# A change to a kernel

A Trainium2 kernel in Tile. Each change is traced through the code before it is run; then its result is given, and at the end why.

## The inputs

From the reference program:

~~~python
D_MODEL = 1024
BATCH = 1
SEQ = 512
DEPTH = 2
CTX_LEN = 256
GRID_W = 64
EPS = 1e-6
ROPE_BASE = 10000.0
Q_BLOCK = 128
f32 = jnp.float32
H_A = 4
DH_A = 64
DV_A = 2 * DH_A
A_W = H_A * DV_A
H_B = 4
DH_B = 128
B_W = H_B * DH_B
GDN_CHUNK = 64
CONV_K = 5
H_C = 8
DH_C = 128
WIN_R = 8
WIN_C = 16
MIX_ODD = H_C * DH_C
MIX_EVEN = A_W + B_W
EVEN_IN = 3 * A_W + 4 * B_W + 4 * H_B
EVEN_CUTS = [A_W, 2 * A_W, 3 * A_W, 3 * A_W + 3 * B_W, 3 * A_W + 4 * B_W]
FF_HIDDEN = ((8 * D_MODEL // 3 + 255) // 256) * 256
N_EVEN = (DEPTH + 1) // 2
N_ODD = DEPTH // 2
N_MIXERS = 3
PLE_DIM = 256
D_FF = 4 * D_MODEL
RMS_EPS = 1e-6
SC_WIDTH = 3
ATTN_HEAD_DIM = 128
ATTN_HEADS_PER_GROUP = D_MODEL // ATTN_HEAD_DIM
DILATED_PATTERNS = ((128, 1), (512, 4), (2048, 16))
N_ATTN_GROUPS = len(DILATED_PATTERNS)
ROPE_THETA = 500000.0
ROPE_DIM = ATTN_HEAD_DIM // 4
D_RNN = 1280
N_LRU_BLOCKS = 10
LRU_BLOCK = D_RNN // N_LRU_BLOCKS
LRU_CONV_WIDTH = 4
LRU_C = 8.0
_drawn_inputs = setup_inputs
def setup_inputs(seed=0):
    out = dict(first_inputs(seed))
    for name, value in second_inputs(seed + 1).items():
        if name != "x":
            out[name + "_2"] = value
    return out
def setup_inputs(seed=0):
    import zlib
    import numpy as np
    out = dict(_drawn_inputs(seed))
    spreads = {}
    factors = {'norm_mix': 7.424,
     'norm_ffn': 4.554,
     'diff_qk_gain': 8.0,
     'diff_lambda': 8.0,
     'diff_subln': 52.936,
     'gdn_norm': 8.0,
     'na_qk_gain': 8.0,
     'na_rpb': 64.0,
     'norm_ple_2': 200.0,
     'norm_mix_2': 7.492,
     'norm_mlp_2': 33.485,
     'p_2': 8.0,
     'attn_w_qkv_2': 3.185,
     'attn_w_o_2': 3.198,
     'ple_w_gate_2': 8.0,
     'ple_w_proj_2': 8.0}
    for name, (base, spread) in spreads.items():
        noise = np.random.default_rng([zlib.crc32(name.encode()), seed]).standard_normal(out[name].shape)
        drawn = base * np.exp(spread * noise) if base else spread * noise
        out[name] = __import__('jax').numpy.asarray(drawn.astype(out[name].dtype))
    for name, factor in factors.items():
        out[name] = (out[name] * factor).astype(out[name].dtype)
    return out
~~~

## The kernel

This version passes the check below. Parts that the changes do not touch are left out, as marked.

~~~python
from contextlib import ExitStack
import concourse.bass as bass
import concourse.tile as tile
from concourse import mybir
from concourse.masks import make_identity
F32 = mybir.dt.float32
FR = mybir.dt.float32r
I32 = mybir.dt.int32
AF = mybir.ActivationFunctionType
ALU = mybir.AluOpType
AX = mybir.AxisListType.X
P = 128
D = 1024
KT = 8
L = 512
C = 256
T = L + C
NTT = T // P
FF = 2816
EPS = 1e-6
LAM_INIT = 0.8 - 0.6
WST = 2
# ... lines 23 to 32 stand in the diff
RSQRT_BITS = 1597463007.0
TWO_PI = 6.283185307179586
PI_A = 6.28125
PI_B = 0.0019340515136718750
PI_C = 1.2556659146e-06
PI_LO = 3.1415925
def blk(w, k0, kt, c0, n):
# ... lines 40 to 43 left out
class Weights:
# ... lines 45 to 52 left out
    def load(self, i):
        b = self.b
        n = sum(kt * m for _, kt, m in self.desc[i][0])
        stage = b.wpool.tile([P, 2048], F32, tag="wst", name="wst", bufs=WST)
        off = 0
        for ap, kt, m in self.desc[i][0]:
            b.nc.sync.dma_start(stage[:, off : off + kt * m].rearrange("p (k n) -> p k n", k=kt), ap)
            off += kt * m
        self.loaded.append((stage, n))
    def split(self, i):
        b = self.b
        nc = b.nc
        stage, n = self.loaded[i]
        self.loaded[i] = None
        desc, raw = self.desc[i]
        if raw:
            ((_, kt, m),) = desc
            self.done.append(stage[:, :n].rearrange("p (k n) -> p k n", k=kt))
            return
        hi = b.wpool.tile([P, 2048], FR, tag="whi", name="whi", bufs=WSP)
        lo = b.wpool.tile([P, 2048], FR, tag="wlo", name="wlo", bufs=WSP)
        nc.scalar.copy(hi[:, :n], stage[:, :n])
        nc.vector.tensor_tensor(lo[:, :n], stage[:, :n], hi.bitcast(F32)[:, :n], ALU.subtract)
        views = []
        off = 0
        for ap, kt, m in desc:
            views.append(
                tuple(t[:, off : off + kt * m].rearrange("p (k n) -> p k n", k=kt) for t in (hi, lo))
            )
            off += kt * m
        self.done.append(views)
    def ahead(self):
        if self.hold:
            return
        while len(self.loaded) < min(len(self.desc), self.pos + WST + 1):
            self.load(len(self.loaded))
        while len(self.done) < min(len(self.desc), self.pos + WSP):
            if self.taken and not self.desc[len(self.done)][1]:
                break
            self.split(len(self.done))
    def get(self):
        self.ahead()
        v = self.done[self.pos]
        self.done[self.pos] = None
        self.pos += 1
        return v
class Builder:
    def __init__(self, ctx, tc, I, out):
        self.tc = tc
        self.nc = nc = tc.nc
        self.I = I
# ... lines 104 to 110 left out
        self.wpool = ctx.enter_context(tc.tile_pool(name="wpool", bufs=2))
        self.keep = ctx.enter_context(tc.tile_pool(name="keep", bufs=1))
# ... lines 113 to 118 left out
        self.ident = self.keep.tile([P, P], F32, name="ident")
# ... lines 120 to 130 left out
        self.steps.append((fn, [(bl, raw) for bl in blocks], lazy))
# ... lines 132 to 167 left out
    def cst(self, name, pack="consts"):
        o, n = OFF[pack][name]
        return self.packs[pack][:, o : o + n]
# ... lines 171 to 173 left out
    def t(self, n=1024):
        return self.tmp.tile([P, 1024], F32, tag="t", name="t", bufs=4)[:, :n]
    def x(self, k, c0, n):
        return self.XT[:, k, c0 : c0 + n] if c0 < L else self.XC[:, k, c0 - L : c0 - L + n]
    def evac(self, dst, src, scale=None):
# ... lines 179 to 188 left out
    def split(self, src, hi, lo):
        self.nc.scalar.copy(hi, src)
        self.nc.vector.tensor_tensor(lo, src, hi.bitcast(F32), ALU.subtract)
    def rsqrt(self, out, ms, scale=None, eps=None, root=None, tag="nw"):
# ... lines 193 to 207 left out
    def product(self, tiles, xh, xl, k0, kt, segs, outs, first=True, last=True):
# ... lines 209 to 219 left out
    def pair(self, tiles, xh, xl, k0=0, kt=KT, outs=None, first=True, last=True):
# ... lines 221 to 225 left out
    def full(self, tiles, xh, xl, k0=0, kt=KT, first=True, last=True):
# ... lines 227 to 251 left out
    def squares(self, k, c0, n, eng=None):
# ... lines 253 to 261 left out
        for c0, n in ((0, L), (L, C)):
# ... lines 263 to 280 left out
        def tile(k):
            t = self.t(n)
            for c0, m in segs:
                v = t[:, c0 : c0 + m]
                g, c = gain(k, c0 > 0), bias(k, c0 > 0)
                if grid and c0 == 0:
                    f = lambda a: a.rearrange("p (r c) -> p c r", c=64)
                    nc.vector.tensor_tensor(
                        v.rearrange("p (c r) -> p c r", r=8), f(self.x(k, c0, m)), f(rb[:, 0:L]), ALU.mult
                    )
                else:
                    nc.vector.tensor_tensor(v, self.x(k, c0, m), rb[:, c0 : c0 + m], ALU.mult)
                nc.scalar.activation(self.hh[:, k, c0 : c0 + m], v, AF.Identity, bias=c, scale=g)
                if k % 2:
                    nc.scalar.activation(v, v, AF.Identity, bias=c, scale=g)
                else:
                    nc.vector.tensor_scalar(v, v, g, c, ALU.mult, ALU.add)
            eng = nc.vector if k % 2 else nc.gpsimd
            eng.tensor_tensor(self.hl[:, k, :], t, self.hh[:, k, :].bitcast(F32), ALU.subtract)
# ... lines 300 to 303 left out
    def open_norm(self, gain):
# ... lines 305 to 307 left out
        self.next.append(self.nh.tile([P, L], F32, name="rb"))
        self.gain = gain
    def feed(self, k):
        nc = self.nc
        self.squares(k, 0, L)
        if self.gain is not None:
            g = self.vec(self.gain[0], self.gain[1] * KT + k)
            hi = self.next[0][:, k, :]
# ... lines 316 to 324 left out
        self.seen = 0
# ... lines 326 to 334 left out
    def later(self, use):
        nc = self.nc
        self.wait.append(use)
# ... lines 338 to 365 left out
        nc.scalar.activation(s, c, AF.Tanh, scale=0.5)
# ... lines 367 to 373 left out
        bufs = {"wst": WST, "whi": WSP, "wlo": WSP}
# ... lines 375 to 395 left out
    def ada_rows(self, v, part):
        nc = self.nc
        l, chunks, r, kk = part
        st, sp = r == kk == 0, r == len(chunks) - 1 and kk == 1
        if st:
            self.adaps = self.pa.tile([P, L], F32, tag="pa", name="pa") if hasattr(self, "pa") else self.ps()[:, 0:L]
        ps = self.adaps
        a = 128 * kk + 32 - 2 * r
        for k in range(4):
            nc.tensor.matmul(
                ps[32 * k : 32 * k + 32, :], self.c2[:, a + 32 * k : a + 32 * k + 32], v[:, k, :],
                start=st, stop=sp,
            )
        if not sp:
            return
        row = self.t(L)
        nc.scalar.copy(row, ps)
        for j in range(4):
            nc.tensor.matmul(
                ps[:, 32 * j : 32 * j + 32], row[:, j * P : (j + 1) * P], self.cst("sel", "fconsts"),
                start=True, stop=True,
            )
        for r, n in enumerate(chunks):
            nc.vector.tensor_tensor(
                self.M[:, l, 4 * n : 4 * n + 4, :],
                ps[:, 0:P].rearrange("p (j r) -> p j r", j=4)[:, :, 2 * r : 2 * r + 2],
                self.vec("ada_b", 48 * l + 4 * n, 4).unsqueeze(2).to_broadcast((P, 4, 2)), ALU.add,
            )
# ... lines 424 to 440 left out
    def mod_norm(self, l, grid=False, first=None):
        G = self.tmp.tile([P, KT, 2], F32, tag="G", name="G")
# ... lines 443 to 447 left out
    def norm_steps(self, l, grid=False, fill=()):
        parts = self.ada_parts(1, fill)
# ... lines 450 to 457 left out
    def open_mod(self, l, side):
        n = L if l else T
        self.enter("nm", nm=(1, None, side))
        parts = [self.nm.tile([P, KT, n + 2], FR, name=m) for m in ("nmh", "nml")]
# ... lines 462 to 464 left out
    def feed_mod(self, k, n):
        nc = self.nc
        hi, lo, _, G = self.feeds
        for z, (c0, m) in enumerate([(0, L)] + ([(L, C)] if n > L else [])):
# ... lines 469 to 475 left out
    def swiglu(self, l):
# ... lines 477 to 481 left out
        if n == T:
            segs, at = [(0, L), (L, C + 2)], [(0, L), (L, T + 2)]
            tokens = lambda a: a[:, 0:T]
            runs = [(lambda a: a[:, 0:L], T), (lambda a: a[:, L:T], T + 1)]
        else:
            segs, at = [(0, C), (C, C + 2)], [(0, C), (L, L + C + 2)]
            tokens = lambda a: a.rearrange("p (s n) -> p s n", n=a.shape[1] // 2)[:, :, 0:C]
            runs = [(tokens, L + C)]
        def product(tile):
            o = self.ps()
            hi, lo, _, _ = self.feeds
            self.product([tile], hi, lo, 0, KT, segs, [[o[:, a:e] for a, e in at]])
            return o
        parts = [(0, 8), (8, 7), (15, 7)]
        for q, (t0, nt) in enumerate(parts):
            def alloc():
                self.uh = self.hid.tile([P, 8, n], FR, tag="uh", name="uh")
                self.ul = self.hid.tile([P, 8, n], FR, tag="ul", name="ul")
            self.step(alloc)
            for i in range(nt):
                def up(v, i=i, start=q == 0 and i == 0):
# ... lines 503 to 542 left out
    def first(self, what):
# ... lines 544 to 550 left out
    def second(self, i):
        I = self.I
# ... lines 553 to 561 left out
        up, dn = I["mlp_w_up_2"][i], I["mlp_w_down_2"][i]
        for q in range(4):
            def alloc():
                self.uh = self.hid.tile([P, 8, L], FR, tag="uh", name="uh")
                self.ul = self.hid.tile([P, 8, L], FR, tag="ul", name="ul")
# ... lines 567 to 678 left out
def even_mixer(b):
# ... lines 680 to 685 left out
    def start():
        b.Y = b.dram.tile([KT, P, T], F32, name="Y")
        b.gate = b.dram.tile([P, NTT, 512], F32, name="gate")
        lv = b.cst("diff_lambda", "reps").rearrange("p (z n) -> p z n", z=4)
        pr = b.dt.tile([P, 2, 64], F32, name="lpr")
# ... lines 691 to 723 left out
    def qk(z):
        def consume(i, ps):
# ... lines 726 to 755 left out
            def turned():
                pt = b.ps()
                for m in range(8):
                    nc.tensor.transpose(pt[:, m * P : (m + 1) * P], o[:, m * P : (m + 1) * P], b.ident)
                dst = b.qkT[z][:, :, 256 * i : 256 * i + 256].rearrange("p h (t n) -> p t h n", t=2)
                src = pt.rearrange("p (t h n) -> p t h n", t=2, h=4)
# ... lines 762 to 776 left out
    scale = 64.0 ** -0.5
# ... lines 778 to 799 left out
    def mixed(u, st):
        e, z, n = st
        nc.vector.scalar_tensor_tensor(e[:, 0, :n], e[:, 1, :n], z[:, 1:2], e[:, 0, :n], ALU.mult, ALU.add)
        pt = b.ds.tile([P, 1024], F32, tag="dpt", name="pt")
# ... lines 804 to 827 left out
    def finished(h):
        pt = b.ds.tile([P, 1024], F32, tag="dpt", name="pt")
# ... lines 830 to 865 left out
        b.pa = b.ds
# ... lines 867 to 891 left out
    def gates2(g):
        pt = b.ps()
        for j in range(NTT):
            nc.tensor.transpose(pt[:, 16 * j : 16 * j + 16], g[0:16, j * P : (j + 1) * P], b.ident[0:16, 0:16])
        gt = pt[:, : 16 * NTT].rearrange("p (t c) -> p t c", c=16)
# ... lines 897 to 902 left out
        nc.scalar.activation(e, e, AF.Exp, scale=-1.0)
# ... lines 904 to 918 left out
    def gates3():
        z = b.la
        pg = b.ps()
# ... lines 922 to 935 left out
    def conv(i, ps):
        xp = b.t(776)
        for c0, n in ((0, 2), (514, 4), (774, 2)):
# ... lines 939 to 948 left out
        else:
            dst = b.t(T)
# ... lines 951 to 953 left out
        def turned():
            pt = b.ps()
            for c in range(NTT):
                nc.tensor.transpose(pt[:, c * P : (c + 1) * P], dst[:, c * P : (c + 1) * P], b.ident)
            b.evac(b.vt[:, :, (i - 8) * P : (i - 7) * P], pt[:, :T].rearrange("p (t n) -> p t n", n=P))
# ... lines 959 to 972 left out
    b.scope_step("gc", gc=(1, None))
    b.scope_step("gs1", pss=(4, SP), gr=(1, None))
    fill = b.ada_parts(0, range(4, 12)) + (b.ada_parts(1, ADA_GDN) if b.two else [])
    b.step(lambda get: delta(b, get, fill), *[b.ada_block(f) for f in fill], raw=True, lazy=True)
# ... lines 977 to 980 left out
    def load():
        b.hh = b.hp.tile([P, 7, T], FR, tag="hh", name="hh")
        b.hl = b.hp.tile([P, 7, T], FR, tag="hl", name="hl")
        for _ in b.last_scan:
            pass
        for k in range(7):
# ... lines 987 to 990 left out
            b.split(y, b.hh[:, k, :], b.hl[:, k, :])
# ... lines 992 to 995 left out
    for k in ((0, 4), (1, 5), (2, 6)):
        def first(v, k=k):
            for j in range(2):
                add(b.full(v[j : j + 1], b.hh, b.hl, 0, 7)[0], k[j])
        b.step(first, tuple(blk(wo, 0, 7, i * P, P) for i in k))
    def last(wl, v):
        tiles = cols(wl)
        for k in (3, 7):
            (o,) = b.full(v[k // 4 : k // 4 + 1], b.hh, b.hl, 0, 7, last=False)
            b.product([tiles[k]], *b.yl, 0, 1, [(0, L), (L, C)], [[o[:, 0:L], o[:, L:T]]], first=False)
# ... lines 1006 to 1010 left out
    b.leave_step("gc")
    b.leave_step("gd")
    b.step(lambda: b.open_mod(0, "left"))
    b.step(last, (blk(wo, 7, 1, 0, D),), tuple(blk(wo, 0, 7, i * P, P) for i in (3, 7)))
    b.leave_step("mo")
    b.leave_step("gs")
    b.step(lambda: delattr(b, "pa"))
    b.step(lambda: b.open_ps("b"))
def delta(b, get, fill):
# ... lines 1020 to 1035 stand in the diff
        H.update(kT=kT, qT=qT)
        st = b.gc.tile([P, 10, NTT], F32, tag="st", name="st", bufs=2)
        ssk, H["ssq"], ik, rk = (st[:, i, :] for i in range(4))
        ktm = b.gr.tile([P, NTT, P], F32, tag="ktm", name="ktm")
        for src, ss in ((kT, ssk), (qT, H["ssq"])):
            for c0, c1 in halves:
                pt = ps1()
                for c in range(c0, c1):
                    nc.tensor.transpose(pt[:, at(c, c0)], src[c], b.ident)
                sq = three(b.t(3 * P))
                nc.scalar.activation(sq, three(pt), AF.Square)
                nc.vector.tensor_reduce(ss[:, c0:c1], sq, AX, ALU.add)
                if src is kT:
                    nc.scalar.copy(ktm[:, c0:c1], three(pt))
            yield
# ... lines 1051 to 1057 stand in the diff
        for d in range(2):
            f = b.gr.tile([P, NTT, P], F32, tag="F", name="F", bufs=2)
# ... lines 1060 to 1069 stand in the diff
                        f[:, c], pg[:, at(c, c0)], AF.Relu, bias=b.G[:, d, c, h : h + 1], scale=-1.0
                    )
                last = three(pg)[:, :, (P - 1) * (1 - d)]
                nc.vector.tensor_tensor(kgs[:, c0:c1], last, b.G[:, d, c0:c1, h], ALU.subtract)
                nc.scalar.activation(gl[:, d, c0:c1], last, AF.Exp)
            nc.scalar.activation(f, f, AF.Exp, scale=-1.0)
            nc.scalar.activation(kgs, kgs, AF.Exp)
# ... lines 1077 to 1181 stand in the diff
        oa = six(b.acc)
        seen = set()
        S = [b.gc.tile([P, P], F32, tag=f"S{d}", name="S") for d in range(2)]
        for s in range(6):
            at_ = [order[d][s] for d in range(2)]
            pa, z, y, t = [None] * 2, [None] * 2, [None] * 2, [None] * 2
            for d, c in enumerate(at_):
                pa[d] = psc()
                if s:
                    nc.tensor.matmul(pa[d][:, 0:P], H["kT"][c], S[d], start=True, stop=True)
                    nc.tensor.matmul(pa[d][:, P : 2 * P], H["qT"][c], S[d], start=True, stop=True)
                    z[d] = b.gc.tile([P, P], F32, tag="zy", name="z", bufs=4)
                    nc.vector.scalar_tensor_tensor(
                        z[d], pa[d][:, 0:P], b.neG[:, d, c, h : h + 1], H["v"][:, c, :], ALU.mult, ALU.add
# ... lines 1196 to 1211 stand in the diff
                nc.tensor.matmul(pc[:, 0:P], H["A"][:, d, c], y[d], start=True, stop=True)
                if s == 0:
                    nc.scalar.copy(S[d], pc[:, P : 2 * P])
                    nc.scalar.activation(oa[:, c], pc[:, 0:P], AF.Copy, scale=-1.0)
                else:
                    if s < 5:
                        nc.vector.scalar_tensor_tensor(
                            S[d], S[d], H["gl"][:, d, c : c + 1], pc[:, P : 2 * P], ALU.mult, ALU.add
                        )
                    nc.vector.tensor_tensor(oa[:, c], t[d], pc[:, 0:P], ALU.subtract)
            seen.update(at_)
            yield
        gt = six(b.t(T))
        nc.sync.dma_start(gt, b.gate[:, :, h * P : (h + 1) * P])
        o = b.acc
        sq = b.t(T)
        nc.scalar.activation(sq, o, AF.Square)
        r = b.tmp.tile([P, 8], F32, tag="rs", name="rs")[:, :NTT]
        nc.vector.tensor_reduce(r, six(sq), AX, ALU.add)
        w_ = b.tmp.tile([P, 8], F32, tag="rs2", name="rs2")[:, :NTT]
# ... lines 1232 to 1238 stand in the diff
        for c0, c1 in halves:
            pt = psc()
            for c in range(c0, c1):
                nc.tensor.transpose(pt[:, at(c, c0)], o[:, c * P : (c + 1) * P], b.ident)
            b.evac(y2[:, c0 * P : c1 * P], pt[:, : 3 * P], b.vec("gdn_norm"))
        if h < 3:
            nc.sync.dma_start(b.Y[4 + h], y2)
        else:
            b.yl = [b.tmp.tile([P, 1024], FR, tag="t", name="yl", bufs=4)[:, :T].unsqueeze(1) for _ in range(2)]
            b.split(y2, b.yl[0][:, 0], b.yl[1][:, 0])
            if b.dbg is not None:
                nc.sync.dma_start(b.dbg[0, 7], y2)
        for r in (h, 4 + h):
            nc.sync.dma_start(b.XT[:, r, :], b.rest[:, r, 0:L])
# ... lines 1253 to 1272 stand in the diff
    w = b.I["odd_w_in"][0]
    wo = b.I["odd_w_out"][0]
    nc = b.nc
    scale = float(P) ** -0.5
    win = [0, 64, 192, 256]
    b.leave_step("ps_b")
    b.scope_step("nps", pa=(1, SP), att=(1, SP))
    b.scope_step("om", hp=(1, None, "right"))
    b.norm_steps(1, True, ADA_NA if b.two else ())
    def start():
# ... lines 1283 to 1287 left out
        nc.vector.tensor_scalar(b.gq, b.vec("na_qk_gain", 0), scale, None, ALU.mult)
    b.step(start)
    flip, unflip = b.cst("flip", "fconsts"), b.cst("unflip", "fconsts")
    kT, qT, V, Vs, B = {}, {}, {}, {}, {}
    def bias(p):
# ... lines 1293 to 1295 left out
        for x in range(8):
            src = bass.AP(tensor=r.tensor, offset=r.offset + (8 * x + 2 * p) * 8 * 63, ap=[[1, 16], [63, 16], [1, 48]])
            nc.scalar.dma_start(al[16 * x : 16 * x + 16], src)
        m = b.cst("namask", "fconsts").rearrange("p (v c) -> p v c", v=3)
        for v in range(3):
            nc.gpsimd.tensor_tensor(
                B[p][:, v].rearrange("p h r c -> p (h r) c"), al[:, :, 16 - 8 * v : 48 - 8 * v],
                m[:, v, :].unsqueeze(1).to_broadcast((P, 16, 32)), ALU.add,
            )
    def columns(view, groups, consume):
        ((wh, wl),) = view
        for t0, nt in groups:
            ps = b.ps()
            for js in ((0, 2), (1, 3)) if nt == 4 else ((0,), (1,)):
                for k in range(KT):
                    for j in js:
                        o = ps[:, 256 * j : 256 * j + 256]
                        at = slice((t0 + j) * P, (t0 + j + 1) * P)
                        nc.tensor.matmul(o, b.hh[:, k, at], wh[:, k, :], start=k == 0, stop=False)
                        nc.tensor.matmul(o, b.hh[:, k, at], wl[:, k, :], start=False, stop=False)
                        nc.tensor.matmul(o, b.hl[:, k, at], wh[:, k, :], start=False, stop=k == KT - 1)
                b.drain()
            consume(t0, nt, ps)
    def normed(ps, nt, dst, perm, gain):
        n = 256 * nt
        x = b.t(n)
        nc.scalar.copy(x, ps[:, :n])
# ... lines 1323 to 1325 left out
        nc.vector.tensor_reduce(r, sq.rearrange("p (g n) -> p g n", n=P), AX, ALU.add)
        b.rsqrt(r, r, 1.0 / P, EPS)
        x3 = x.rearrange("p (g n) -> p g n", n=P)
        nc.vector.tensor_tensor(x3, x3, r.unsqueeze(2).to_broadcast((P, 2 * nt, P)), ALU.mult)
        def turned():
            pt = b.ps()
            for m in range(2 * nt):
                nc.tensor.transpose(pt[:, m * P : (m + 1) * P], x[:, m * P : (m + 1) * P], perm)
            src = pt[:, :n].rearrange("p (t h n) -> p h t n", t=nt, h=2)
            d = lambda h: dst(h).rearrange("p (t n) -> p t n", n=P)
            nc.scalar.activation(d(0), src[:, 0], AF.Copy, scale=gain)
            nc.vector.tensor_scalar(d(1), src[:, 1], gain, None, ALU.mult)
        b.defer(turned)
    ALL = ((0, 4), (4, 2))
    def project(p):
        def kfn(v):
            b.queue += [lambda: None] * (NOP0 if p == 0 else NOP1)
            bias(p)
            kT[p] = b.na.tile([P, 2, T], F32, tag="kT", name="kT", bufs=2)
# ... lines 1345 to 1359 left out
        def qfn(v):
            qT[p] = b.na.tile([P, 2, L], F32, tag="qT", name="qT", bufs=2)
# ... lines 1362 to 1382 left out
    def mixed(e):
        pt = b.att.tile([P, 512], F32, tag="apt", name="pt")
# ... lines 1385 to 1389 left out
    def values(p, h, t, pT):
        if t == 0:
            b.po = b.pa.tile([P, L], F32, tag="pa", name="po")
# ... lines 1393 to 1403 left out
        src = b.po.rearrange("p (c r) -> p c r", r=8)
# ... lines 1405 to 1411 left out
        if p == 3:
            hi = rows(b.hh[:, k, :])
# ... lines 1414 to 1440 left out
    for i in range(0, KT, 2):
        def first(v, i=i):
# ... lines 1443 to 1447 left out
        tiles = cols(v)
# ... lines 1449 to 1494 left out
def dilated(b):
    nc = b.nc
    NB = (7, 4, 4)
    scale = float(P) ** -0.5
# ... lines 1499 to 1519 left out
        c0 = 4 * min(g, 1) + 2 * i
        return [b.rt[:, c0 + j : c0 + j + 1] for j in range(2)]
    def rotated(i, ps, g, ft):
# ... lines 1523 to 1538 left out
        def turned():
            pt = b.ps()
            for m in range(8):
                nc.tensor.transpose(pt[:, m * P : (m + 1) * P], x[:, m * P : (m + 1) * P], b.ident)
            src = pt.rearrange("p (t h n) -> p t h n", t=2, h=4)
# ... lines 1544 to 1591 left out
    def factors(hf):
# ... lines 1593 to 1597 left out
        for g in range(2):
# ... lines 1599 to 1605 left out
            wt = b.dil.tile([P, 4, 3, 4], F32, tag="fw", name="fw", bufs=2)
# ... lines 1607 to 1617 left out
    def values(hf):
# ... lines 1619 to 1625 left out
        E, V, fac = b.E, b.V, b.fac
# ... lines 1627 to 1634 left out
        def turned(h, g):
            n = NB[g]
            pt = b.ps()
# ... lines 1638 to 1670 left out
    for hf in range(2):
        def clear():
            b.E, b.st, b.fm, b.V = [], [], [], []
        b.step(clear)
        for g in range(3):
            for a in range(2):
                def qk(*views, g=g, a=a):
# ... lines 1678 to 1681 left out
                    b.fm.append(ft)
# ... lines 1683 to 1687 left out
        for g in range(3):
            def vfn(*views, g=g, hf=hf):
# ... lines 1690 to 1695 left out
                b.V.append(v)
# ... lines 1697 to 1716 left out
PACKS = {
    "vecs": [
        ("norm_mix", 16), ("norm_ffn", 16), ("norm_mix_2", 16), ("norm_mlp_2", 16), ("norm_ple_2", 16),
        ("norm_final_2", 8), ("sc_w_conv_2", 24), ("ada_b", 96), ("cc", 16), ("diff_subln", 1), ("gdn_norm", 1),
        ("na_qk_gain", 2), ("gdn_conv", 60),
    ],
    "reps": [("diff_qk_gain", 128), ("diff_lambda", 256)],
    "greps": [("gdn_a_log", 8), ("gdn_dt_bias", 8)],
    "consts": [
# ... lines 1726 to 1733 stand in the diff
    _o = 0
    OFF[_pack] = {}
    for _n, _w in _items:
        OFF[_pack][_n] = (_o, _w)
        _o += _w
def constants():
    import numpy as np
    NEG = np.float32(-1e30)
    c = {}
    c["invf"] = np.broadcast_to((500000.0 ** (-2.0 * np.arange(16) / 32)).astype(np.float32), (P, 16))
    q, k = np.arange(P)[:, None], np.arange(P)[None, :]
    c["cmask"] = np.where(k <= q, 0, NEG)
    c["g0mask"] = np.concatenate([np.where(k >= q, 0, NEG), c["cmask"]], 1)
    c["g2mask"] = np.where((k <= q) & (k % 4 == q % 4), 0, NEG)
    c["sel"] = (q % 32 == np.arange(32)[None]) * 1.0
    t = np.arange(L)
    inv = np.float32(10000.0) ** (-np.arange(16, dtype=np.float32) / np.float32(16))
    ang = np.concatenate([(t // 64)[:, None] * inv, (t % 64)[:, None] * inv], -1).astype(np.float32)
    tok = lambda a: a.reshape(4, P, 32).transpose(1, 0, 2).reshape(P, P)
    c["ropec"], c["ropes"] = tok(np.cos(ang)), tok(np.sin(ang))
    r, a = np.arange(P) // 16, np.arange(P) % 16
    f = np.zeros((P, P))
    f[(15 - a) * 8 + 7 - r, np.arange(P)] = 1
    c["flip"], c["unflip"] = f, f.T
    m = np.empty((P, 3, 32), np.float32)
    for v, (t0, k0) in enumerate(((0, 0), (16, 8), (48, 32))):
        qc = t0 + 15 - a[:, None]
        kc = k0 + np.arange(32)[None, :]
        s = np.clip(qc - 8, 0, 48)
        m[:, v] = np.where((kc >= s) & (kc < s + 16), 0, NEG)
    c["namask"] = m.reshape(P, 96)
    s, e = q, k
    c["bm"] = (s // 16 == e // 16) * 1.0
    c["dm"] = (q % 16 == np.arange(16)[None]) * 1.0
# ... lines 1768 to 1778 stand in the diff
    }
WEIGHTS = (
    "ada_w", "ffn_w_in", "ffn_w_out", "even_w_in", "even_w_out", "odd_w_in", "odd_w_out", "sc_w_in_2", "sc_w_out_2",
    "attn_w_qkv_2", "attn_w_o_2", "mlp_w_up_2", "mlp_w_down_2", "ple_w_gate_2", "ple_w_proj_2",
)
def layout(inputs):
    import numpy as np
    a = {n: np.ascontiguousarray(inputs[n]) for n in WEIGHTS}
    a["xT"] = np.ascontiguousarray(inputs["x"][0].T)
    a["ctxT"] = np.ascontiguousarray(inputs["ctx"][0].T)
    a["pT"] = np.ascontiguousarray(inputs["p_2"][:, 0].transpose(0, 2, 1))
    src = dict(inputs)
    src["cc"] = np.concatenate([np.asarray(inputs["c"]).reshape(-1), np.asarray(inputs["c_ctx"]).reshape(-1)])
    a["vecs"] = np.ascontiguousarray(
        np.concatenate([np.asarray(src[n]).reshape(-1, P).T for n, _ in PACKS["vecs"]], axis=1)
    )
    for pack in ("reps", "greps"):
        rep = np.concatenate([np.asarray(inputs[n]).reshape(-1) for n, _ in PACKS[pack]])
        a[pack] = np.ascontiguousarray(np.broadcast_to(rep, (P, rep.size)))
    a.update(constants())
    t = np.arange(L)
    order = np.stack([t, t.reshape(P, 4).T.reshape(-1)])
    a["pos"] = np.ascontiguousarray(inputs["positions_2"][0][order].reshape(8, P).T)
    rpb = np.pad(inputs["na_rpb"][0], ((0, 0), (0, 0), (16, 16)))
    a["rpbr"] = np.ascontiguousarray(np.stack([rpb[:, x : x + 8] for x in range(8)]))
    return a
def build(tc, I, out, parts=("1.0", "1.1", "2.0", "2.1"), dbg=None):
    with ExitStack() as ctx:
# ... lines 1807 to 1809 left out
        first = [p for p in parts if p[0] == "1"]
        second = [p for p in parts if p[0] == "2"]
        b.two = len(first) == 2
        if first:
            b.enter("first", fp=(1, None))
# ... lines 1815 to 1819 left out
            if first[0] == "1.0":
# ... lines 1821 to 1825 left out
            if first[0] == "1.0":
# ... lines 1827 to 1829 left out
            for p in first:
                b.first(p)
            if first[-1] == "1.0":
                b.step(b.xc.close)
            b.leave_step("first")
# ... lines 1835 to 1852 left out
def kernel(**inputs):
# ... lines 1854 to 1860 left out
    I = {
# ... lines 1862 to 1869 left out
~~~

## The check

Each version is built for the chip and then run in the instruction-level simulator with its race detector on. The run must end, and the outputs must be finite and agree with the reference within bounds. A version can fail by a data race, a semaphore race, a deadlock, NaN or inf, wrong values, a read of memory that it has not written, or a refusal by the build. The simulator fills memory that was never written with NaN and refuses most reads of bytes that still belong to an earlier tile. Tile gives a tile its slot at its first write; tiles of one tag take their slots in the order in which the code first writes them, while other ready work may be reordered; a deadlock over slots is found when the kernel is built. The race detector takes semaphore waits and drains, with what follows from them, as order. Queue order serves between TensorE's matmuls and transposes, except in the row-tile case below; on another engine it does not order a compute instruction's write after an earlier compute instruction's read, whatever the distance. It also counts as data races, when nothing orders them, two engines on one PSUM bank and 32-partition quadrant, reads included; two matmuls from different row tiles of one tiling mode into one bank and quadrant; and two Pool instructions in which different Q7 cores both read or both write the same 16 partitions, the cores being counted from each operand's start partition. A wait on an engine's compute instruction covers its earlier compute instructions. Most reads of SBUF or PSUM bytes last written under another tensor's name are refused, padding included.

## Change 1, to the kernel above

~~~diff
--- before.py
+++ after.py
@@ -23,10 +23,9 @@
 WSP = 2
 ADA_GDN = (0, 1, 2, 3, 6, 7, 8, 9, 10, 11)
 ADA_NA = (4, 5)
-GSLOT = 13
-GLAG = 2
-GADA = 8
-GM = 4
+GSLOT = 14
+GSOLVE = 20
+GADA = 6
 NOP0 = 7
 NOP1 = 6
 LATER = (0, 1, 1, 1, 0, 0)
@@ -1020,16 +1019,27 @@
     nc = b.nc
     order = [[4, 5, 0, 1, 2, 3], [5, 4, 3, 2, 1, 0]]
     six = lambda a: a.rearrange("p (t n) -> p t n", n=P)
-    bcn = lambda a: a.unsqueeze(2).to_broadcast((P, NTT, P))
     halves = ((0, 3), (3, 6))
     ps1 = lambda: b.pss.tile([P, 512], F32, tag="ps1", name="ps1")
     psc = lambda: b.psc.tile([P, 512], F32, tag="psc", name="psc")
     tri = [b.cst(f"tri{d}", "gconsts") for d in range(2)]
     bm, dm = (b.cst(n, "gconsts") for n in ("bm", "dm"))
-    dmc = dm.unsqueeze(1).to_broadcast((P, NTT, 16))
     at = lambda c, c0: slice((c - c0) * P, (c - c0 + 1) * P)
     three = lambda ps: six(ps[:, : 3 * P])
+    triple = lambda a: a.unsqueeze(1).to_broadcast((P, 3, P))
     heads = {}
+    idr = b.gk.tile([P, P], FR, name="idr")
+    nc.vector.tensor_copy(idr, b.ident)
+    off = [b.gk.tile([P, P], FR, name=f"off{d}") for d in range(2)]
+    for d in range(2):
+        nc.vector.tensor_scalar(off[d], tri[d], -1.0, 1e30, ALU.add, ALU.mult)
+    sel = b.wpool.tile([P, 2048], FR, tag="wlo", name="rowsel", bufs=WSP).rearrange("p (j n) -> p j n", j=16)
+    nc.vector.tensor_tensor(
+        sel, bm.unsqueeze(1).to_broadcast((P, 16, P)), dm.unsqueeze(2).to_broadcast((P, 16, P)), ALU.mult
+    )
+    u32 = b.wpool.tile([P, 2048], F32, tag="wlo", name="u32", bufs=WSP)[:, : 2 * T]
+    nc.vector.memset(u32, 0.0)
+    u32 = u32.rearrange("p (d c n) -> p d c n", d=2, n=P)
     def common(h):
         H = heads[h] = {}
         kT, qT = ([b.x(r, c * P, P) for c in range(NTT)] for r in (4 + h, h))
@@ -1051,7 +1061,8 @@
         b.rsqrt(ik, ssk, 1.0, EPS, rk)
         nc.vector.tensor_tensor(ik, ik, ik, ALU.mult)
         v = H["v"] = b.vt[:, :, h * P : (h + 1) * P]
-        nc.gpsimd.tensor_tensor(v, v, bcn(rk), ALU.mult)
+        for c in range(NTT):
+            nc.scalar.activation(v[:, c], v[:, c], AF.Copy, scale=rk[:, c : c + 1])
         gl = H["gl"] = b.gc.tile([P, 2, NTT], F32, tag="gl", name="gl", bufs=2)
         kg = H["kg"] = b.gc.tile([P, 2, NTT, P], F32, tag="kg", name="kg", bufs=2)
         F = []
@@ -1060,10 +1071,11 @@
             kap, kgs = st[:, 4 + 2 * d, :], st[:, 5 + 2 * d, :]
             for c0, c1 in halves:
                 pg = ps1()
+                nc.tensor.matmul(three(pg), idr, triple(off[d]), start=True, stop=False)
                 for c in range(c0, c1):
                     nc.tensor.matmul(
                         pg[:, at(c, c0)], b.la[:, c, 4 * d + h : 4 * d + h + 1].to_broadcast((P, P)), tri[d],
-                        start=True, stop=True,
+                        start=False, stop=c == c1 - 1,
                     )
                 for c in range(c0, c1):
                     nc.scalar.activation(
@@ -1077,105 +1089,144 @@
             nc.vector.tensor_tensor(kap, b.beta[:, :, 4 * d + h], ik, ALU.mult)
             nc.vector.tensor_tensor(kgs, kgs, kap, ALU.mult)
             nc.vector.tensor_scalar(kap, kap, -1.0, None, ALU.mult)
-            nc.vector.tensor_tensor(f, f, bcn(kap), ALU.mult)
-            nc.gpsimd.tensor_tensor(kg[:, d], ktm, bcn(kgs), ALU.mult)
+            for c in range(NTT):
+                nc.scalar.activation(f[:, c], f[:, c], AF.Copy, scale=kap[:, c : c + 1])
+            for c in range(NTT):
+                nc.scalar.activation(kg[:, d, c], ktm[:, c], AF.Copy, scale=kgs[:, c : c + 1])
             F.append(f)
             yield
-        U = H["U"] = [b.gr.tile([P, NTT, P], F32, tag=f"U{d}", name="U") for d in range(2)]
+        U = H["U"] = b.gr.tile([P, 2, NTT, P], F32, tag="U", name="U", bufs=2)
         A = H["A"] = b.gc.tile([P, 2, NTT, P], F32, tag="A", name="A", bufs=2)
-        for src, dst in ((kT, U), (qT, [A[:, 0], A[:, 1]])):
+        for src, dst in ((kT, U), (qT, A)):
             for c0, c1 in halves:
                 pk = ps1()
                 for c in range(c0, c1):
                     nc.tensor.matmul(pk[:, at(c, c0)], kT[c], src[c], start=True, stop=True)
                 for d in range(2):
-                    nc.vector.tensor_tensor(dst[d][:, c0:c1], three(pk), F[d][:, c0:c1], ALU.mult)
+                    nc.vector.tensor_tensor(dst[:, d, c0:c1], three(pk), F[d][:, c0:c1], ALU.mult)
                 yield
+        H["P"] = b.gc.tile([P, 2, NTT, P], F32, tag="Pm", name="Pm", bufs=2)
+        yield
+    def dirs(t, o0, o1, *dims):
+        return bass.AP(tensor=t.tensor, offset=t.offset + o0, ap=[t.ap[0], [o1 - o0, 2], *dims])
+    def solve(h):
+        U, Pm = heads[h]["U"], heads[h]["P"]
+        ud = b.gr.tile([P, 2, NTT, 32], F32, tag="ud", name="ud")
+        for a in range(0, P, 32):
+            nc.scalar.copy(ud[a : a + 32], U[a : a + 32, :, :, a : a + 32])
+        um = b.cst("um", "gconsts").rearrange("p (d n) -> p d n", d=2)
         for d in range(2):
-            nc.gpsimd.tensor_tensor(A[:, d], A[:, d], tri[d].unsqueeze(1).to_broadcast((P, NTT, P)), ALU.mult)
-        H["P"] = [b.gc.tile([P, NTT, P], F32, tag=f"Pm{d}", name="Pm", bufs=2) for d in range(2)]
+            nc.vector.tensor_tensor(
+                ud[:, d], ud[:, d], um[:, d].unsqueeze(1).to_broadcast((P, NTT, 32)), ALU.mult
+            )
+        uc = b.gr.tile([P, 2 * NTT, 16], F32, tag="uc", name="uc")
+        nc.vector.tensor_reduce(uc, ud.rearrange("p d c (k e) -> p (d c) e k", e=16), AX, ALU.add)
+        dmc = dm.unsqueeze(1).to_broadcast((P, 2 * NTT, 16))
+        nc.vector.tensor_tensor(uc, uc, dmc, ALU.add)
+        us = b.gr.tile([P, 2, 2 * NTT * 16], FR, tag="us", name="us")
+        uf = uc.rearrange("p c e -> p (c e)")
+        b.split(uf, us[:, 0], us[:, 1])
+        u16 = b.wpool.tile([P, 2048], F32, tag="whi", name="u16", bufs=WSP)[:, : 2 * T]
+        u16 = u16.rearrange("p (d c n) -> p d c n", d=2, n=P)
+        for d in range(2):
+            m = b.cst(f"lv{d}", "gconsts").unsqueeze(1).to_broadcast((P, NTT, P))
+            nc.vector.tensor_tensor(u16[:, d], U[:, d], m, ALU.mult)
         yield
-    def solve(h, d):
-        U, Pm = heads[h]["U"][d], heads[h]["P"][d]
-        um = six(b.t(T))
-        nc.vector.tensor_tensor(um, U, b.cst(f"um{d}", "gconsts").unsqueeze(1).to_broadcast((P, NTT, P)), ALU.mult)
-        uc = b.gr.tile([P, NTT, 16], F32, tag="uc", name="uc", bufs=2)
-        nc.vector.tensor_reduce(uc, um.rearrange("p c (k e) -> p c e k", e=16), AX, ALU.add)
-        nc.vector.tensor_tensor(uc, uc, dmc, ALU.add)
-        vj = b.gr.tile([P, 16, 96], F32, tag="vj", name="vj")
-        nc.vector.tensor_tensor(
-            vj, uc.rearrange("p c e -> p (c e)").unsqueeze(1).to_broadcast((P, 16, 96)),
-            dm.unsqueeze(2).to_broadcast((P, 16, 96)), ALU.mult,
-        )
-        vj = vj.rearrange("p j n -> p (j n)")
-        wt = [b.wpool.tile([P, 2048], F32, tag=t, name=t, bufs=WSP) for t in ("whi", "wlo")]
-        ul = [six(wt[i][:, o : o + T]) for i, o in ((0, 0), (1, 0), (1, T))]
-        for l in range(3):
-            m = b.cst(f"lv{1 - d}{l}", "gconsts").unsqueeze(1).to_broadcast((P, NTT, P))
-            nc.gpsimd.tensor_tensor(ul[l], U, m, ALU.mult)
+        n2 = 2 * NTT * 16
+        ub = b.gr.tile([P, 16 * n2], F32, tag="ub", name="ub")
+        for j in range(0, 16, 2):
+            pu = ps1()
+            for i in range(2):
+                o = pu[:, n2 * i : n2 * i + n2]
+                nc.tensor.matmul(o, sel[:, j + i], us[:, 0], start=True, stop=False)
+                nc.tensor.matmul(o, sel[:, j + i], us[:, 1], start=False, stop=True)
+            nc.scalar.copy(ub[:, n2 * j : n2 * j + 2 * n2], pu[:, : 2 * n2])
+            if j % 4 == 2:
+                yield
+        pc = b.gr.tile([P, n2], F32, tag="pc", name="pc")
+        nc.vector.tensor_copy(pc.rearrange("p (c e) -> p c e", e=16), dmc)
+        pr = b.gr.tile([P, n2], F32, tag="pr", name="pr")
+        for i in range(1, 16):
+            n, r = i + 1, 15 - i
+            p4 = pr[:, : 2 * NTT * n].rearrange("p (d c j) -> p d c j", d=2, j=n)
+            nc.vector.tensor_tensor(
+                p4, dirs(pc, 0, NTT * 16 + r, [16, NTT], [1, n]),
+                dirs(ub, i, r * n2 + NTT * 16 + r, [16, NTT], [n2, n]), ALU.mult,
+            )
+            nc.vector.tensor_reduce(dirs(pc, i, NTT * 16 + r, [16, NTT]), p4, AX, ALU.add)
+            if i in (4, 8, 12):
+                yield
+        pc4 = pc.rearrange("p (d c e) -> p d c e", d=2, e=16)
+        for d in range(2):
+            nc.vector.tensor_tensor(
+                Pm[:, d].rearrange("p c (k e) -> p c k e", e=16), pc4[:, d].unsqueeze(2).to_broadcast((P, NTT, 8, 16)),
+                bm.rearrange("p (k e) -> p k e", e=16).unsqueeze(1).to_broadcast((P, NTT, 8, 16)), ALU.mult,
+            )
         yield
-        ub = b.gr.tile([P, 16, NTT, 16], F32, tag=f"ub{d}", name="ub")
-        uf = ub.rearrange("p j c e -> p (j c e)")
-        for z in range(0, 1536, 512):
-            pu = ps1()
-            nc.tensor.matmul(pu, bm, vj[:, z : z + 512], start=True, stop=True)
-            nc.scalar.copy(uf[:, z : z + 512], pu)
-        yield
-        pc = b.gr.tile([P, NTT, 16], F32, tag="pc", name="pc", bufs=2)
-        nc.vector.tensor_copy(pc, dmc)
-        pr = b.gr.tile([P, 96], F32, tag="pr", name="pr", bufs=2)
-        for e in range(1, 16) if d == 0 else range(14, -1, -1):
-            js = slice(0, e + 1) if d == 0 else slice(e, 16)
-            n = js.stop - js.start
-            p3 = pr[:, : NTT * n].rearrange("p (c j) -> p c j", j=n)
-            nc.vector.tensor_tensor(p3, pc[:, :, js], ub[:, js, :, e].rearrange("p j c -> p c j"), ALU.mult)
-            nc.vector.tensor_reduce(pc[:, :, e], p3, AX, ALU.add)
-            if e in (5, 10):
-                yield
-        nc.vector.tensor_tensor(
-            Pm.rearrange("p c (k e) -> p c k e", e=16), pc.unsqueeze(2).to_broadcast((P, NTT, 8, 16)),
-            bm.rearrange("p (k e) -> p k e", e=16).unsqueeze(1).to_broadcast((P, NTT, 8, 16)), ALU.mult,
-        )
-        yield
-        Qm = b.gr.tile([P, NTT, P], F32, tag=f"Qm{d}", name="Qm")
-        for c0, c1 in halves:
+        Qm = b.gr.tile([P, 2, NTT, P], F32, tag="Qm", name="Qm")
+        parts = [(d, c0, c1) for d in range(2) for c0, c1 in halves]
+        for d, c0, c1 in parts:
             pt = ps1()
             for c in range(c0, c1):
-                nc.tensor.transpose(pt[:, at(c, c0)], Pm[:, c], b.ident)
-            nc.scalar.copy(Qm[:, c0:c1], three(pt))
+                nc.tensor.transpose(pt[:, at(c, c0)], Pm[:, d, c], b.ident)
+            nc.scalar.copy(Qm[:, d, c0:c1], three(pt))
+        for d in range(2):
+            for a in (0, 64):
+                j, e = (a, a + 32) if d == 0 else (a + 32, a)
+                nc.scalar.copy(u32[j : j + 32, d, :, e : e + 32], U[j : j + 32, d, :, e : e + 32])
         yield
-        for l in range(2):
-            vv = b.gr.tile([P, NTT, P], F32, tag="vv", name="vv", bufs=2)
-            for c0, c1 in halves:
+        H = P // 2
+        lo, hi = slice(0, H), slice(H, P)
+        ends = ((lo, hi), (hi, lo))
+        quarter = lambda a: a[:, : NTT * H].rearrange("p (c n) -> p c n", n=H)
+        for l, ul in enumerate((u16, u32)):
+            vv = b.gr.tile([P, 2, NTT, P], F32, tag="vv", name="vv")
+            for d, c0, c1 in parts:
                 pv = ps1()
+                nc.tensor.matmul(three(pv), idr, triple(idr), start=True, stop=False)
                 for c in range(c0, c1):
-                    nc.tensor.matmul(pv[:, at(c, c0)], ul[l][:, c], Qm[:, c], start=True, stop=True)
-                nc.scalar.copy(vv[:, c0:c1], three(pv))
+                    nc.tensor.matmul(
+                        pv[:, at(c, c0)], ul[:, d, c], Qm[:, d, c], start=False, stop=c == c1 - 1
+                    )
+                nc.scalar.copy(vv[:, d, c0:c1], three(pv))
+                if (d, c0) == (0, 3):
+                    yield
             yield
-            for c0, c1 in halves:
-                pe = ps1()
-                for c in range(c0, c1):
-                    nc.tensor.matmul(pe[:, at(c, c0)], Pm[:, c], vv[:, c], start=True, stop=True)
+            for d, c0, c1 in parts:
+                if l == 0:
+                    pe = ps1()
+                    for c in range(c0, c1):
+                        nc.tensor.matmul(pe[:, at(c, c0)], Pm[:, d, c], vv[:, d, c], start=True, stop=True)
+                elif c0 == 0:
+                    J = ends[d][0]
+                    pe = quarter(ps1())
+                    for c in range(NTT):
+                        nc.tensor.matmul(pe[J, c], Pm[J, d, c, J], vv[J, d, c, J], start=True, stop=True)
                 pd = ps1()
                 for c in range(c0, c1):
-                    nc.tensor.matmul(pd[:, at(c, c0)], vv[:, c], Pm[:, c], start=True, stop=True)
-                nc.vector.tensor_tensor(Qm[:, c0:c1], three(pe), Qm[:, c0:c1], ALU.add)
-                nc.vector.tensor_tensor(Pm[:, c0:c1], three(pd), Pm[:, c0:c1], ALU.add)
+                    nc.tensor.matmul(pd[:, at(c, c0)], vv[:, d, c], Pm[:, d, c], start=True, stop=True)
+                if l == 0:
+                    nc.scalar.copy(Qm[:, d, c0:c1], three(pe))
+                elif c0 == 0:
+                    nc.scalar.copy(Qm[J, d, :, J], pe[J])
+                nc.vector.tensor_copy(Pm[:, d, c0:c1], three(pd))
+                if (d, c0) == (0, 3):
+                    yield
             yield
-        H = P // 2
-        lo, hi = slice(0, H), slice(H, P)
-        J, E = (lo, hi) if d == 0 else (hi, lo)
-        quarter = lambda a: a[:, : NTT * H].rearrange("p (c n) -> p c n", n=H)
-        vv = b.gr.tile([P, NTT, P], F32, tag="vv", name="vv", bufs=2)
-        pv = quarter(ps1())
-        for c in range(NTT):
-            nc.tensor.matmul(pv[E, c], ul[2][:, c, E], Qm[:, c, J], start=True, stop=True)
-        nc.scalar.copy(vv[E, :, 0:H], pv[E])
+        vv = b.gr.tile([P, 2, NTT, P], F32, tag="vv", name="vv")
+        for d in range(2):
+            J, E = ends[d]
+            pv = quarter(ps1())
+            for c in range(NTT):
+                nc.tensor.matmul(pv[E, c], U[J, d, c, E], Qm[J, d, c, J], start=True, stop=True)
+            nc.scalar.copy(vv[E, d, :, 0:H], pv[E])
         yield
-        pd = quarter(ps1())
-        for c in range(NTT):
-            nc.tensor.matmul(pd[J, c], vv[E, c, 0:H], Pm[E, c, E], start=True, stop=True)
-        nc.vector.tensor_tensor(Pm[J, :, E], pd[J], Pm[J, :, E], ALU.add)
+        for d in range(2):
+            J, E = ends[d]
+            pd = quarter(ps1())
+            for c in range(NTT):
+                nc.tensor.matmul(pd[J, c], vv[E, d, c, 0:H], Pm[E, d, c, E], start=True, stop=True)
+            nc.scalar.copy(Pm[J, d, :, E], pd[J])
         yield
     def scan(h):
         H = heads[h]
@@ -1196,16 +1247,16 @@
                     )
                     t[d] = b.gc.tile([P, P], F32, tag="qs", name="qs", bufs=2)
                     nc.scalar.activation(t[d], pa[d][:, P : 2 * P], AF.Copy, scale=b.eG[:, d, c, h : h + 1])
-                    if c in seen:
-                        nc.gpsimd.tensor_tensor(t[d], t[d], oa[:, c], ALU.add)
                 else:
                     z[d] = H["v"][:, c, :]
             for d, c in enumerate(at_):
                 pu = pa[d][:, 2 * P : 3 * P]
-                nc.tensor.matmul(pu, H["P"][d][:, c], z[d], start=True, stop=True)
+                nc.tensor.matmul(pu, H["P"][:, d, c], z[d], start=True, stop=True)
                 y[d] = b.gc.tile([P, P], F32, tag="zy", name="y", bufs=4)
                 nc.scalar.copy(y[d], pu)
             for d, c in enumerate(at_):
+                if c in seen:
+                    nc.vector.tensor_tensor(t[d], t[d], oa[:, c], ALU.add)
                 pc = psc()
                 if s < 5:
                     nc.tensor.matmul(pc[:, P : 2 * P], H["kg"][:, d, c], y[d], start=True, stop=True)
@@ -1232,7 +1283,8 @@
         nc.vector.tensor_scalar(w_, H["ssq"], EPS, 4.0 * P * EPS, ALU.add, ALU.mult)
         nc.vector.scalar_tensor_tensor(r, r, 4.0 / P, w_, ALU.mult, ALU.add)
         b.rsqrt(r, r, tag="nws")
-        nc.gpsimd.tensor_tensor(gt, gt, bcn(r), ALU.mult)
+        for c in range(NTT):
+            nc.scalar.activation(gt[:, c], gt[:, c], AF.Copy, scale=r[:, c : c + 1])
         yield
         nc.vector.tensor_tensor(six(o), six(o), gt, ALU.mult)
         y2 = b.t(T)
@@ -1253,20 +1305,23 @@
             nc.sync.dma_start(b.XC[:, r, :], b.rest[:, r, L:T])
     work = []
     for h in range(4):
-        work += [(GSLOT * h, common(h)), (GSLOT * h + 9, solve(h, 0)), (GSLOT * h + 9 + GLAG, solve(h, 1))]
+        work += [(GSLOT * h, common(h)), (GSLOT * h + 9, solve(h))]
         if h < 3:
-            work.append((GSLOT * h + 9 + GLAG + 13, scan(h)))
+            work.append((GSLOT * h + 9 + GSOLVE, scan(h)))
     b.last_scan = scan(3)
     b.W.taken = True
     fill = list(fill)
-    slot = 0
+    slots = 3 * GSLOT + 9 + GSOLVE
+    first = slots - GADA
+    slot, given = 0, 0
     while work:
         work = [(s, g) for s, g in work if s > slot or next(g, g) is not g]
         slot += 1
-        if fill and slot > GADA and slot % GM:
-            b.ada_rows(get(), fill.pop(0))
-    while fill:
-        b.ada_rows(get(), fill.pop(0))
+        while given < len(fill) and slot > GADA and given * first < len(fill) * (slot - GADA):
+            b.ada_rows(get(), fill[given])
+            given += 1
+    for part in fill[given:]:
+        b.ada_rows(get(), part)
     b.W.taken = False
 def odd_mixer(b):
     SP = bass.MemoryType.PSUM
@@ -1726,8 +1781,7 @@
         ("invf", 16), ("cmask", P), ("g0mask", 2 * P), ("g2mask", P),
     ],
     "fconsts": [("sel", 32), ("ropec", P), ("ropes", P), ("flip", P), ("unflip", P), ("namask", 96)],
-    "gconsts": [("tri0", P), ("tri1", P), ("bm", P), ("um0", P), ("um1", P), ("dm", 16)]
-    + [(f"lv{d}{l}", P) for d in range(2) for l in range(3)],
+    "gconsts": [("tri0", P), ("tri1", P), ("bm", P), ("um", 64), ("dm", 16), ("lv0", P), ("lv1", P)],
 }
 OFF = {}
 for _pack, _items in PACKS.items():
@@ -1768,11 +1822,11 @@
     for d in range(2):
         ok = (s <= e) if d == 0 else (s >= e)
         c[f"tri{d}"] = ok * 1.0
-        c[f"um{d}"] = c["bm"] * ok * (s != e)
-        for l in range(3):
-            n = 16 << l
-            up = ((s // n) % 2 == 0) & (e // n == s // n + 1)
-            c[f"lv{d}{l}"] = (up.T if d == 0 else up) * 1.0
+        up = ((s // 16) % 2 == 0) & (e // 16 == s // 16 + 1)
+        c[f"lv{d}"] = (up.T if d else up) * 1.0
+    x = np.arange(32)[None, :]
+    same = q % 32 // 16 == x // 16
+    c["um"] = np.concatenate([same * (q % 16 < x % 16), same * (q % 16 > x % 16)], 1) * 1.0
     return {
         pack: np.ascontiguousarray(np.concatenate([c[n].astype(np.float32) for n, _ in PACKS[pack]], axis=1))
         for pack in ("consts", "fconsts", "gconsts")
~~~

### Trace

1. Hunks, in order.
 - Constants: GSLOT 14, new GSOLVE 20, GADA 6; GLAG and GM go.
 - delta head: `idr`, `off0`, `off1` (FR, pool `b.gk`); `rowsel` and `u32` in wpool tag "wlo".
 - common: v, F and kg, and in scan gt, are scaled per chunk on ScalarE. The mask is added in PSUM tile `pg`. U becomes one [P,2,6,128] tile with bufs=2, and Pm becomes one tile.
 - solve: one generator for both directions, with new tiles ud, uc, us, ub, pc, pr, Qm, vv and u16 in "whi".
 - scan: the `c in seen` add moves later and onto VectorE; P is indexed `[:, d, c]`.
 - Work list, fill pacing, gconsts packing and masks.

2. Mask. `off[d]` = (tri-1)*1e30 gives 0 where tri is 1 and -1e30 elsewhere. `matmul(three(pg), idr, triple(off[d]), start=True)` writes 384 columns (1536 B, one bank) and sets their bits. The three F32 matmuls with start=False then add to them, with stop on the last. Is `last` polluted? For d=0 it is column 127, where tri0[m,127]=1 for every m. For d=1 it is column 0, where tri1[m,0]=1. Both columns have offset 0. Masked entries give Relu(1e30+G), then Exp with scale -1, which is 0. No inf or NaN arises, and 0 times kap is 0. F is now triangular with its diagonal kept, which replaces the removed `tri` multiply of A.

3. The diagonal of U is nonzero. Its readers are ud (times `um`, strict), u16 (times `lv`), the u32 off-diagonal 32-blocks and `U[J, d, c, E]`. None takes the diagonal.

4. Masks. The old code read `lv{1-d}` with up.T at d=0, so direction 0 got `up`. The new lv0 is `up` and is read at d=0, which is the same. `um`: q%16 < x%16 within the same 16-block for d=0, the reverse for d=1. Its width is 2*32=64, matching PACKS.

5. ub. n2=192. `sel[p,j,n]`=bm[p,n]*dm[p,j], so the matmul selects row j of n's block. The hi and lo parts of `us` are both FR and both written by `b.split`. Each pu uses 384 columns. The second i's start clears the bits of the first group, but that group has already stopped and its data stays. ub is filled for j=0..15, 3072 columns.

6. Recurrence. i=1: r=14, n=2. d=0 reads pc 0..1 and ub[j=0..1, e=1]; d=1 starts at pc 96+14 and at ub 14*192+96+14, i.e. j=14..15, e=14. i=8: r=7, n=9, with d=1 covering j=7..15. i=15: r=0, n=16; the d=1 start is 96 and the last element is 15*192+96+80=3056, below 3072. The outputs land at e=i and e=r. The old loops have the same range. The operands have three free dims. `dirs` needs `.tensor`, `.offset` and `.ap` on a tile; the printed `bias` builds an AP in the same way from a DRAM view. The tile class is not printed.

7. Levels. vv = I + ul^T Q. pe = P^T vv = Q + P^T ul^T Q, and pd = vv^T P = P + Q^T ul P. Plain copies therefore equal the old adds. At l=1 only `Qm[J, d, :, J]` is needed, since the last level reads only that part of Qm, and its product can be taken over rows J alone, since Pm is 32-block diagonal there. The last level reads U[J,E] and Qm[J,J], writes vv[E,..,0:64], and sets Pm[J,E], which was zero before, so copying is right. Only the written part of vv is read.

8. u32: memset covers all 1536 columns. Per head, j/e pairs (0,32),(64,96) for d=0 and (32,0),(96,64) for d=1 are rewritten. The rest stays zero. `rowsel` fills all 2048 columns.

9. Do 64-row tiles collide in a bank? Each pv, pe or pd tile holds matmuls of one row tile only, and d=0 and d=1 take separate ps1 tiles. Slot reuse waits for the ScalarE or VectorE evacuation, which itself waited for the matmul. lhsT and rhs share their start partition (0 or 64). Closed by `pe = quarter(ps1())` and its two sister calls.

10. Yields. common: 2+2+4+1=9, run at slots 14h..14h+8, so solve at 14h+9 finds H["P"]. solve: 1+4+3+1+1+4+4+1+1=20, run at 14h+9..14h+28, so scan at 14h+29 finds the finished P. GSOLVE=20 agrees.

11. Overlap of solves. solve(h+1) starts at 14h+23, when solve(h) is in its 15th trip, past ud, uc, us, ub, pc and pr. Qm comes at its 10th trip, slot 14h+32, after solve(h) ended. U has bufs=2: U(h) is last read at 14h+27 and U(h+2) is written from 14h+32.

12. Slot cycle? st(h) is read late: `w_` reads H["ssq"] at 14h+35, while common(h+2) first writes st at 14h+28. Its four `sq` tiles can hold all four "t" slots, behind which gt and sq of scan(h) queue. The `w_` instruction itself reads only ssq and writes tag rs2, so it needs no "t" slot and can be issued early. It then frees st(h). The former pacing (common(h+2) at 13h+26, tail at 13h+30) had the same order. kg(h+2) and gl(h+2), traced at 14h+30, wait for scan(h) up to s=4 (14h+33). Those steps use psc, zy, qs, S and acc, none held by common. A(h+2) is written at 14h+34, after scan(h) s=5, since scan(h) comes earlier in `work`. No cycle is found.

13. "wlo" is held by rowsel and u32 throughout delta. Can a weight split want it? `if self.taken and not self.desc[...][1]: break` stops that. At entry, blocks ahead are raw fill parts (at least 8). Later splits wait for all solves, already traced. u16 uses "whi" with two slots.

14. scan. At s=1 d=0 takes c=5, written by d=1 at s=0, so `seen` holds it and t exists. `seen.update` still follows the loop, and d=0 and d=1 touch different c. The add's accesses of t and oa are ordered by Tile's semaphores.

15. Fill: first=71-6=65, and by slot 71 given has reached len(fill). The tail loop takes any rest, and blocks are requested in the same order.

16. Space per partition. gr old 48384 B, new 51456 B (+3072). gconsts 1424 to 720 columns (-2816). gk +1536. Net is +1792 B at bufs=1. The pool totals and the opening of `b.gk` are in left-out lines, so no sum can be formed.

17. Legality. FR operands are all written as FR (`tensor_copy`, `tensor_scalar`, `tensor_tensor`, `b.split`). GpSimd touches no PSUM. As the Trainium skill's PSUM page states, only the first matmul may clear the bits; the grouped matmuls in `pg` and `pv` follow this.

18. Weighing. No fault is established. The riskiest new accesses are the hand-built `dirs` patterns, whose extremes close at 3056 < 3072, and the stretched schedule, closed by the independence of `w_` from tag "t". What remains open is the small space growth and the unprinted `b.gk`. The forecast is a pass.

Verdict before the run: it passes the check (chance of passing: 77 in 100).

### Result

The version passed the check.

## Why change 1 passed

A near version deadlocked:

~~~text
DeadlockException: Deadlock detected!
Tile pc_4724 (needed by I-4725, InstTensorCopy from kernel.py::1150) is waiting for a slot of tag 'pc' (without tag= or offset=, a tile's tag is its name) of pool 'gr' (bufs=1); all of that tag's slots are held by pc_4004.
Tile U_3693 (needed by I-3699, InstTensorTensor from kernel.py::1106) is waiting for a slot of tag 'U' (without tag= or offset=, a tile's tag is its name) of pool 'gr' (bufs=1); all of that tag's slots are held by U_3370.
[cut]
~~~

From that version to this one:

~~~diff
--- before.py
+++ after.py
@@ -25,5 +25,5 @@
 ADA_NA = (4, 5)
 GSLOT = 14
-GSOLVE = 19
+GSOLVE = 20
 GADA = 6
 NOP0 = 7
@@ -1096,5 +1096,5 @@
             F.append(f)
             yield
-        U = H["U"] = b.gr.tile([P, 2, NTT, P], F32, tag="U", name="U")
+        U = H["U"] = b.gr.tile([P, 2, NTT, P], F32, tag="U", name="U", bufs=2)
         A = H["A"] = b.gc.tile([P, 2, NTT, P], F32, tag="A", name="A", bufs=2)
         for src, dst in ((kT, U), (qT, A)):
@@ -1132,7 +1132,4 @@
             m = b.cst(f"lv{d}", "gconsts").unsqueeze(1).to_broadcast((P, NTT, P))
             nc.vector.tensor_tensor(u16[:, d], U[:, d], m, ALU.mult)
-            for a in (0, 64):
-                j, e = (a, a + 32) if d == 0 else (a + 32, a)
-                nc.scalar.copy(u32[j : j + 32, d, :, e : e + 32], U[j : j + 32, d, :, e : e + 32])
         yield
         n2 = 2 * NTT * 16
@@ -1149,5 +1146,5 @@
         pc = b.gr.tile([P, n2], F32, tag="pc", name="pc")
         nc.vector.tensor_copy(pc.rearrange("p (c e) -> p c e", e=16), dmc)
-        pr = b.gr.tile([P, n2], F32, tag="pr", name="pr", bufs=2)
+        pr = b.gr.tile([P, n2], F32, tag="pr", name="pr")
         for i in range(1, 16):
             n, r = i + 1, 15 - i
@@ -1174,4 +1171,8 @@
                 nc.tensor.transpose(pt[:, at(c, c0)], Pm[:, d, c], b.ident)
             nc.scalar.copy(Qm[:, d, c0:c1], three(pt))
+        for d in range(2):
+            for a in (0, 64):
+                j, e = (a, a + 32) if d == 0 else (a + 32, a)
+                nc.scalar.copy(u32[j : j + 32, d, :, e : e + 32], U[j : j + 32, d, :, e : e + 32])
         yield
         H = P // 2
~~~

The fragile place is `u32`: one tile serves every head, while two solves overlap. solve(h) reads it at level l=1 in its trips 15 and 16, slots 14h+23 and 14h+24. solve(h+1) starts at 14h+23.

The near version copied `U` into `u32` in trip 1. That copy for head h+1 preceded, in code order, solve(h)'s d=1 reads in slot 14h+24. Those matmuls therefore depended on U(h+1). With `U` at one slot, U(h+1) waited for U(h), whose last read, `U[J, d, c, E]` in slot 14h+27, depends on the same matmuls through `vv` and `Qm`. That closes a cycle.

The message names U_3693 waiting for U_3370, likely heads 1 and 0. pc_4724 waiting for pc_4004 is likely a consequence: head 1's recurrence lacks its U.

Here the copies stand after the `Qm` transposes, in trip 10, slot 14h+32 for head h+1, past those reads. `bufs=2` also lets U(h+1) be written at 14h+18, before U(h) is finished. With the second slot but the early copy, solve(h) would read the next head's blocks (not run). The rules come from the code order and from Tile's slot rule; the message confirms the U wait.

On a chip. No chip run of this version is shown, and a pass in the simulator leaves that open.

The trace in hindsight. The forecast was right, but on incomplete reasons. Step 11 decided the U part: last read 14h+27, U(h+2) from 14h+32. Step 8 said only "Per head" the blocks "are rewritten"; it never placed that write against solve(h)'s reads at 14h+23 and 14h+24, so the main risk stayed unchecked.

Step 18 is false in "whose extremes close at 3056": at i=1, d=1 reaches 15*192+96+14+80 = 3070, still below 3072.

The pass settles that the `dirs` patterns on tiles build, that the 1792 B of growth fits, and that `b.gk` exists. Steps 6 and 16 left these to unprinted code. Step 13's raw blocks ahead also rested on left-out lines.

To carry over. When solves of successive heads are made to overlap, place each write to a scratch tile shared across heads in code order against the previous head's last read, and check whether that write's source needs a slot the previous head still holds.
